# A change to a kernel

A Trainium2 kernel in Tile for eight cores. Each change is traced through the code before it is run; then its result is given, and at the end why.

## The inputs

From the reference program:

~~~python
D_MODEL = 2048
BATCH = 1
SEQ = 512
DEPTH = 1
CHUNK = 64
Q_BLOCK = 128
SB_HEADS = 8
SB_HEAD_DIM = 128
SB_WIDTH = SB_HEADS * SB_HEAD_DIM
SA_HEADS = 8
SA_HEAD_DIM = 128
SA_WIDTH = SA_HEADS * SA_HEAD_DIM
IDX_HEADS = 16
IDX_DIM = 64
TOPK_MAX = 256
RMS_EPS = 1e-6
IN_WIDTH = 4 * SB_WIDTH + 4 * SA_WIDTH + IDX_HEADS * IDX_DIM + IDX_DIM + IDX_HEADS + 2 * D_MODEL
kernel_name = "hybrid_stickbreak_dsa_gated_block"
_drawn_inputs = setup_float32
def setup_float32(seed: int = 0) -> dict:
    key = jax.random.key(0)
    ks = jax.random.split(key, 7)
    x = jax.random.normal(ks[0], (BATCH, SEQ, D_MODEL), jnp.float32)
    norm_gain = 1.0 + 0.01 * jax.random.normal(ks[1], (DEPTH, D_MODEL), jnp.float32)
    w_in = jax.random.normal(ks[2], (DEPTH, D_MODEL, IN_WIDTH), jnp.float32) * D_MODEL ** -0.5
    w_branch_sb = jax.random.normal(ks[3], (DEPTH, SB_WIDTH, D_MODEL), jnp.float32) * SB_WIDTH ** -0.5
    w_branch_sa = jax.random.normal(ks[4], (DEPTH, SA_WIDTH, D_MODEL), jnp.float32) * SA_WIDTH ** -0.5
    w_out = jax.random.normal(ks[5], (DEPTH, D_MODEL, D_MODEL), jnp.float32) * D_MODEL ** -0.5
    final_norm_gain = 1.0 + 0.01 * jax.random.normal(ks[6], (D_MODEL,), jnp.float32)
    return {"x": x, "norm_gain": norm_gain, "w_in": w_in, "w_branch_sb": w_branch_sb,
            "w_branch_sa": w_branch_sa, "w_out": w_out, "final_norm_gain": final_norm_gain}
def setup_float32(seed=0):
    import zlib
    import numpy as np
    out = dict(_drawn_inputs(seed))
    spreads = {}
    factors = {'norm_gain': 3.462, 'final_norm_gain': 5.574}
    for name, (base, spread) in spreads.items():
        noise = np.random.default_rng([zlib.crc32(name.encode()), seed]).standard_normal(out[name].shape)
        drawn = base * np.exp(spread * noise) if base else spread * noise
        out[name] = __import__('jax').numpy.asarray(drawn.astype(out[name].dtype))
    for name, factor in factors.items():
        out[name] = (out[name] * factor).astype(out[name].dtype)
    return out
def setup_inputs():
    return {k: jnp.asarray(v).astype(jnp.bfloat16) for k, v in setup_float32(0).items()}
~~~

## The kernel

This version passes the check below.

~~~python
import numpy as np
import concourse.bass as bass
from concourse import mybir
from concourse.libnrt import PhysicalAddress, get_dma_mask_from_physical
from concourse.masks import make_identity
from concourse.replica_groups import logical_to_physical_core_id
BF = mybir.dt.bfloat16
F32 = mybir.dt.float32
ACT = mybir.ActivationFunctionType
ALU = mybir.AluOpType
AX = mybir.AxisListType
GROUPS = [list(range(8))]
NEG = -1.0e30
GONE = -3.0e38
GONE_T = -2.0e38
def input_shard_spec():
    cols = ("core_a", "core_b", "hbm")
    return {
        "x": (None, cols, None),
        "w_branch_sb": (None, None, cols),
        "w_branch_sa": (None, None, cols),
        "w_out": (None, None, cols),
        "final_norm_gain": (cols,),
    }
def kernel(tc, ins, outs):
    nc = tc.nc
    x, w_in, out = ins["x"][0], ins["w_in"][0], outs[0][0]
    P, S, D, KT = 128, 512, 2048, 16
    wv_all = w_in.rearrange("(k p) c -> p k c", p=P)
    pid_s = nc.sync.partition_id()
    slopes = np.exp2(-(np.arange(8, dtype=np.float32) + 1.0))
    cst_np = np.zeros((8, P, 4), np.float32)
    cst_np[:, :, 0] = slopes[:, None]
    cst_np[:, :, 1] = (64.0 * (np.arange(8) + 1.0))[:, None]
    cst_d = nc.inline_tensor(cst_np, name="percore")
    with tc.sbuf_pool(name="const", bufs=1) as cp, tc.sbuf_pool(name="act", bufs=1) as ap, \
            tc.sbuf_pool(name="wts", bufs=4) as wp, tc.sbuf_pool(name="tmp", bufs=2) as tp, \
            tc.psum_pool(name="mm", bufs=3) as mmp, tc.psum_pool(name="tps", bufs=2) as tpp, \
            tc.psum_pool(name="at", bufs=2) as atp, tc.psum_pool(name="acc", bufs=1) as accp:
        G_SB, G_SA = 9296, 11344
        xown = tp.tile([64, D], BF, name="xown", bufs=1)
        nc.sync.dma_start(out=xown[:], in_=x[:, :])
        gnat = cp.tile([KT, P], BF, name="gnat")
        nc.sync.dma_start(out=gnat[:], in_=ins["norm_gain"][0].rearrange("(k p) -> k p", p=P))
        w_kw = cp.tile([P, KT, 80], BF, name="w_kw")
        nc.sync.dma_start(out=w_kw[:], in_=wv_all[:, :, 9216:9296])
        def load_w(col0, stride=P, after=None):
            t = wp.tile([P, KT, P], BF, tag="w", name="w_in")
            if after is not None:
                nc.gpsimd.tensor_copy(out=t[0:1, 0, 0:1], in_=after)
            nc.sync.dma_start(out=t[:], in_=wv_all[:, :, bass.ds(pid_s * stride + col0, P)])
            return t
        w_qi = wp.tile([P, KT, P], BF, tag="w", name="w_qi")
        def load_qi(k0, k1):
            nc.sync.dma_start(out=w_qi[:, k0:k1, :], in_=wv_all[:, k0:k1, bass.ds(pid_s * P + 8192, P)])
        cst = cp.tile([P, 16], F32, name="cst")
        nc.sync.dma_start(out=cst[:, 0:4], in_=cst_d[bass.ds(pid_s, 1), :, :].rearrange("o p f -> (o p) f"))
        load_qi(0, 4)
        ident = cp.tile([P, P], BF, name="ident")
        make_identity(nc, ident[:])
        ET = mybir.EngineType
        order = tc.manual_schedule(engines={ET.PE, ET.Activation, ET.DVE})
        order.__enter__()
        early = tc.manual_schedule(engines={ET.Pool, ET.SP})
        early.__enter__()
        warm = atp.tile([P, S], F32, tag="at", name="warm")
        def warmup(n):
            for _ in range(n):
                nc.tensor.matmul(warm[:, 0:P], lhsT=ident[:], rhs=ident[:], start=True, stop=True)
        warmup(10)
        xo = cp.tile([P, KT, 64], BF, name="xo")
        xops = [tpp.tile([P, 8, P], BF, tag="tps", name="xops") for _ in range(2)]
        def x_transposes(k0, k1):
            for k in range(k0, k1):
                nc.tensor.transpose(xops[k // 8][:, k % 8, 0:64], xown[:, k * P:(k + 1) * P], ident[0:64, 0:64])
        x_transposes(0, 8)
        nc.vector.tensor_copy(out=xo[:, 0:4, :], in_=xops[0][:, 0:4, 0:64])
        nc.scalar.copy(out=w_qi[0:1, 4, 0:1], in_=xops[0][0:1, 7, 0:1])
        load_qi(4, 8)
        gps = accp.tile([P, 8, P], BF, tag="acc", name="gps")
        nc.tensor.transpose(gps[:, 0, 0:KT], gnat[:], ident[0:KT, 0:KT])
        gT = cp.tile([P, KT], F32, name="gT")
        nc.vector.tensor_copy(out=gT[:], in_=gps[:, 0, 0:KT])
        x_transposes(8, 16)
        xgf = cp.tile([P, KT, 64], F32, tag="t_w_branch_sb", name="xgf")
        xg2 = cp.tile([P, 2, KT, 64], BF, name="xg2")
        for g in range(2):
            ks = slice(8 * g, 8 * g + 8)
            nc.vector.tensor_tensor(out=xgf[:, ks], in0=xops[g][:, :, 0:64],
                                    in1=gT[:, ks].unsqueeze(2).to_broadcast([P, 8, 64]), op=ALU.mult)
            nc.scalar.copy(out=xg2[:, 0, ks], in_=xgf[:, ks])
            if g == 0:
                nc.scalar.copy(out=xo[:, 4:8, :], in_=xops[0][:, 4:8, 0:64])
                nc.scalar.copy(out=w_qi[0:1, 8, 0:1], in_=xo[0:1, 4, 0:1])
                load_qi(8, 12)
        wq2 = cp.tile([P, 2, KT, P], BF, tag="big_e", name="wq2")
        def fold_wq(c):
            for j in range(5):
                if (c, j) == (1, 2):
                    nc.vector.tensor_copy(out=w_qi[0:1, 12, 0:1], in_=wq2[0:1, 1, 4, 0:1])
                    load_qi(12, 16)
                k = 4 * c + j
                if j < 4:
                    nc.vector.tensor_scalar(out=wq2[:, 0, k, :], in0=w_qi[:, k, :], scalar1=gT[:, k:k + 1],
                                            scalar2=None, op0=ALU.mult)
                if j > 0:
                    nc.vector.scalar_tensor_tensor(out=wq2[:, 1, k - 1, :], in0=w_qi[:, k - 1, :],
                                                   scalar=gT[:, k - 1:k], in1=wq2[:, 0, k - 1, :], op0=ALU.mult,
                                                   op1=ALU.subtract)
        fold_wq(0)
        nc.vector.tensor_copy(out=xo[:, 8:16, :], in_=xops[1][:, :, 0:64])
        xR = cp.tile([P, 4, 8, 4, 64], BF, tag="big_d", name="xR")
        xov = xo[:].rearrange("p (c k) f -> p c (k f)", c=4)
        with tc.collective(replica_groups=GROUPS, shared_outs=[xR[:]], sems=4, stream="x") as cc:
            def send_x(c):
                return cc.remote_dma_broadcast_einops(xR[:, c].rearrange("p r k f -> p r (k f)"), xov[:, c],
                                                      remote_sem=cc.sems[c], repeat="R p f -> S p R f")
            inc = [send_x(0), send_x(1)]
            identf = cp.tile([P, P], F32, name="identf")
            make_identity(nc, identf[:])
            onesf = cp.tile([P, P], F32, name="onesf")
            nc.gpsimd.memset(onesf[:], 1.0)
            epst = cp.tile([P, 16], F32, name="epst")
            nc.gpsimd.memset(epst[:], -0.5)
            dist = cp.tile([P, S], F32, name="dist")
            nc.gpsimd.iota(dist[:], pattern=[[-1, S]], base=384, channel_multiplier=1,
                           allow_small_or_imprecise_dtypes=True)
            kio = cp.tile([64, S], F32, name="kio")
            nc.gpsimd.iota(kio[:], pattern=[[1, S]], base=0, channel_multiplier=0, allow_small_or_imprecise_dtypes=True)
            nv = cp.tile([64, S], F32, name="nv")
            nc.gpsimd.tensor_scalar(out=nv[:], in0=kio[:], scalar1=cst[0:64, 1:2], scalar2=None, op0=ALU.is_ge)
            inc += [send_x(2), send_x(3)]
            nc.gpsimd.tensor_tensor(out=xg2[:, 1], in0=xgf[:], in1=xg2[:, 0], op=ALU.subtract)
            for c in range(4):
                cc.wait_inc(cc.sems[c], inc[c], acquire=[xR[:, c]])
        def xr(k):
            return xR[:, k // 4, :, k % 4, :]
        xT = cp.tile([P, KT, S], BF, tag="big_b", name="xT")
        def gain_x(k, eng):
            dst = xT[:, k, :].rearrange("p (r f) -> p r f", r=8)
            if eng == "v":
                nc.vector.tensor_scalar(out=dst, in0=xr(k), scalar1=gT[:, k:k + 1], scalar2=None, op0=ALU.mult)
            else:
                nc.scalar.activation(out=dst, in_=xr(k), func=ACT.Copy, scale=gT[:, k:k + 1])
        ssq_t = cp.tile([64, 16], F32, name="ssq")
        ssq = ssq_t[:, 0:1]
        sq = cp.tile([64, D], BF, tag="t_w_branch_sa", name="sq")
        nc.scalar.activation(out=sq[:], in_=xown[:], func=ACT.Square, accum_out=ssq)
        ms_t = cp.tile([64, 16], F32, name="ms")
        ms = ms_t[:, 0:1]
        rso_t = cp.tile([64, 16], F32, name="rso")
        rso = rso_t[:, 0:1]
        dg = cp.tile([64, 64], F32, name="dg")
        fold_wq(1)
        nc.vector.tensor_scalar(out=ms, in0=ssq, scalar1=1.0 / D, scalar2=1e-6, op0=ALU.mult, op1=ALU.add)
        nc.gpsimd.tensor_tensor(out=rso, in0=ms, in1=epst[0:64, 0:1], op=ALU.pow)
        kst = ap.tile([P, 8, 2, 64], BF, name="kst")
        nc.gpsimd.memset(kst[64:128, :, 1, :], 0.0)
        w_ksb = wp.tile([P, KT, P], BF, tag="w", name="w_in")
        nc.vector.tensor_copy(out=w_ksb[0:1, 0, 0:1], in_=wq2[0:1, 1, 7, 0:1])
        nc.sync.dma_start(out=w_ksb[:], in_=wv_all[:, :, bass.ds(pid_s * P + 1024, P)])
        fold_wq(2)
        nc.vector.tensor_scalar(out=dg[:], in0=identf[0:64, 0:64], scalar1=rso, scalar2=None, op0=ALU.mult)
        gain_x(2, "v")
        gain_x(3, "v")
        fold_wq(3)
        for c in range(4):
            gain_x(4 * c, "a")
            gain_x(4 * c + 1, "a")
        bias = cp.tile([P, S], F32, name="bias")
        nc.scalar.activation(out=bias[:], in_=dist[:], func=ACT.Abs, scale=cst[:, 0:1])
        esel = cp.tile([P, P], BF, name="esel")
        nc.gpsimd.tensor_scalar(out=esel[:], in0=ident[:], scalar1=NEG, scalar2=None, op0=ALU.mult)
        ipair = cp.tile([P, 64], F32, name="ipair")
        nc.gpsimd.tensor_tensor(out=ipair[:], in0=identf[:, 0:64], in1=identf[:, 64:128], op=ALU.add)
        mneg = cp.tile([64, S], F32, name="mneg")
        nc.gpsimd.tensor_scalar(out=mneg[:], in0=nv[:], scalar1=NEG, scalar2=None, op0=ALU.mult)
        warmup(15)
        pk = atp.tile([P, S], F32, tag="at", name="pk")
        def pk_half(l, k0=0, k1=KT):
            for k in range(k0, k1):
                nc.tensor.matmul(pk[0:80, 0:64], lhsT=w_kw[:, k, :], rhs=xg2[:, l, k, :],
                                 start=(l == 0 and k == 0), stop=(l == 1 and k == KT - 1))
        ps_qi = mmp.tile([P, S], F32, tag="mm", name="ps_qi")
        def qi_chunk(c):
            for k in range(4 * c, 4 * c + 4):
                for l in range(2):
                    nc.tensor.matmul(ps_qi[:], lhsT=wq2[:, l, k, :], rhs=xr(k), start=(k == 0 and l == 0),
                                     stop=(k == KT - 1 and l == 1))
        pk_half(0, 0, 8)
        qi_chunk(0)
        qi_chunk(1)
        pk_half(0, 8, KT)
        qi_chunk(2)
        pk_half(1)
        rown = cp.tile([P, 64], F32, name="rown")
        rps = atp.tile([P, S], F32, tag="at", name="rps")
        nc.tensor.matmul(rps[:, 0:64], lhsT=onesf[0:64, :], rhs=dg[:], start=True, stop=True)
        nc.vector.tensor_copy(out=rown[:], in_=rps[:, 0:64])
        kf = ap.tile([64, 64], F32, name="kf")
        nc.vector.tensor_tensor(out=kf[:], in0=pk[0:64, 0:64], in1=rown[0:64, :], op=ALU.mult)
        khl = ap.tile([64, 2, 64], BF, name="khl")
        nc.vector.tensor_copy(out=khl[:, 0, :], in_=kf[:])
        nc.vector.tensor_tensor(out=khl[:, 1, :], in0=kf[:], in1=khl[:, 0, :], op=ALU.subtract)
        wT = ap.tile([P, 2, 64], F32, name="wT")
        for d in range(2):
            nc.vector.tensor_copy(out=wT[64:80, d, :], in_=pk[64:80, 0:64])
        for k in (6, 7, 10, 11):
            gain_x(k, "v")
        qi_chunk(3)
        qhl = ap.tile([P, 2, S], BF, name="qhl")
        nc.scalar.copy(out=qhl[:, 0, :], in_=ps_qi[:])
        nc.vector.tensor_tensor(out=qhl[:, 1, :], in0=ps_qi[:], in1=qhl[:, 0, :], op=ALU.subtract)
        gain_x(14, "v")
        gain_x(15, "v")
        rbc4 = cp.tile([P, 8, 64], F32, name="rbc4")
        rbc = rbc4[:].rearrange("p r f -> p (r f)")
        qst = ap.tile([P, 8, 2, 64], BF, name="qst")
        xresT = cp.tile([P, 2, 8, 64], BF, name="xresT")
        with tc.collective(replica_groups=GROUPS, shared_outs=[qst[:], kst[:], rbc4[:], xresT[:]], sems=4,
                           stream="idx") as cc:
            i3 = cc.remote_dma_broadcast_einops(rbc4[:], rown[:], remote_sem=cc.sems[2], repeat="R p f -> S p R f")
            i1 = cc.remote_dma_broadcast_einops(kst[64:128, :, 0, :], khl[:, 0, :], remote_sem=cc.sems[0],
                                                repeat="R p f -> S p R f")
            i1 += cc.remote_dma_broadcast_einops(kst[0:64], khl[:], remote_sem=cc.sems[0],
                                                 repeat="R p l f -> S p R l f")
            i2 = 0
            for l in range(2):
                for h in range(2):
                    i2 += cc.remote_dma_broadcast_einops(
                        qst[l * 64:(l + 1) * 64, :, h, :],
                        qhl[h * 64:(h + 1) * 64, l, :].rearrange("p (s f) -> p s f", s=8),
                        remote_sem=cc.sems[1], rearrange="R p S f -> S p R f")
            cc.wait_inc(cc.sems[0], i1, acquire=[kst[:]])
            cc.wait_inc(cc.sems[1], i2, acquire=[qst[:]])
            cc.wait_inc(cc.sems[2], i3, acquire=[rbc4[:]])
            i4 = sum(cc.remote_dma_broadcast_einops(xresT[:, j], xo[:].rearrange("p (s j) f -> p j s f", s=8)[:, j],
                                                    remote_sem=cc.sems[3], rearrange="R p S f -> S p R f")
                     for j in range(2))
            cc.wait_inc(cc.sems[3], i4, acquire=[xresT[:]])
        early.__exit__(None, None, None)
        gate_mark = qhl[0:1, 1, 0:1]
        w_qsb = load_w(0, after=gate_mark)
        w_v = cp.tile([P, KT, 2, P], BF, tag="big_c", name="w_v")
        nc.gpsimd.tensor_copy(out=w_v[0:1, 0, 0, 0:1], in_=gate_mark)
        nc.sync.dma_start(out=w_v[:, :, 0, :], in_=wv_all[:, :, bass.ds(pid_s * P + 2048, P)])
        nc.gpsimd.tensor_copy(out=w_v[0:1, 0, 1, 0:1], in_=gate_mark)
        nc.sync.dma_start(out=w_v[:, :, 1, :], in_=wv_all[:, :, bass.ds(pid_s * P + 6144, P)])
        w_zsb = load_w(3072, after=gate_mark)
        w_ksa = load_w(5120, after=gate_mark)
        w_qsa = load_w(4096)
        w_zsa = load_w(7168)
        wg = [load_w((G_SB if i < 2 else G_SA) + (i % 2) * P, stride=256) for i in range(4)]
        clock = [0.0]
        deferred = []
        def defer(us, fn):
            deferred.append((clock[0] + us, len(deferred), fn))
        def run_deferred():
            while True:
                due = sorted([d for d in deferred if d[0] <= clock[0]])
                if not due:
                    return
                deferred.remove(due[0])
                due[0][2]()
        def scaled(ps, out_ap, scale=1.0):
            raw = tp.tile([P, S], F32, tag="raw", name="raw")
            nc.scalar.activation(out=raw[:], in_=ps[:], func=ACT.Copy, scale=scale)
            nc.gpsimd.tensor_tensor(out=out_ap, in0=raw[:], in1=rbc, op=ALU.mult)
        def proj(w, name, done):
            ps = mmp.tile([P, S], F32, tag="mm", name="ps_" + name)
            for k in range(KT):
                nc.tensor.matmul(ps[:], lhsT=w[:, k, :], rhs=xT[:, k, :], start=(k == 0), stop=(k == KT - 1))
                yield 0.262
            done(ps)
        HS = 128.0 ** -0.5
        res = {}
        def qk(w, name, scale):
            t = ap.tile([P, S], BF, name=name)
            res[name] = t
            return proj(w, name, lambda ps: scaled(ps, t[:], scale))
        def zproj(w, name):
            t = ap.tile([P, S], F32, name=name)
            res[name] = t
            def done(ps):
                zt = tp.tile([P, S], F32, tag="e0", name="zt")
                scaled(ps, zt[:])
                def act():
                    th = tp.tile([P, S], F32, tag="zth", name="zth")
                    nc.scalar.activation(out=th[:], in_=zt[:], func=ACT.Tanh, scale=0.5)
                    nc.gpsimd.tensor_tensor(out=th[:], in0=th[:], in1=zt[:], op=ALU.mult)
                    nc.gpsimd.tensor_tensor(out=t[:], in0=th[:], in1=zt[:], op=ALU.add)
                defer(2.0, act)
            return proj(w, name, done)
        gts = [ap.tile([P, 2, S], F32, name="gt%d" % b) for b in range(2)]
        def gate(i):
            t = gts[i // 2][:, i % 2, :]
            def done(ps):
                nc.vector.tensor_tensor(out=t, in0=ps[:], in1=rbc, op=ALU.mult)
                defer(1.5, lambda: nc.scalar.activation(out=t, in_=t, func=ACT.Tanh, scale=0.5))
            return proj(wg[i], "g%d" % i, done)
        v = ap.tile([P, 4, 2, P], BF, name="v")
        rstd = cp.tile([P, 16], F32, name="rstd")
        def vproj():
            for tp2 in range(2):
                ps = mmp.tile([P, 2, 256], F32, tag="mm", name="ps_v")
                for tt in range(2):
                    t = tp2 * 2 + tt
                    for k in range(KT):
                        nc.tensor.matmul(ps[:, tt, :], lhsT=xT[:, k, t * P:(t + 1) * P],
                                         rhs=w_v[:, k, :, :].rearrange("p a b -> p (a b)"),
                                         start=(k == 0), stop=(k == KT - 1))
                        yield 0.131
                for tt in range(2):
                    t = tp2 * 2 + tt
                    nc.scalar.activation(out=v[:, t, :, :].rearrange("p a b -> p (a b)"), in_=ps[:, tt, :],
                                         func=ACT.Copy, scale=rstd[:, t:t + 1])
        queue = [qk(w_ksb, "k_sb", 1.0), qk(w_qsb, "q_sb", HS), vproj(), zproj(w_zsb, "z_sb"),
                 qk(w_ksa, "k_sa", 1.0), qk(w_qsa, "q_sa", HS), zproj(w_zsa, "z_sa"),
                 gate(0), gate(1), gate(2), gate(3)]
        queue_left = [len(queue)]
        def fill(us):
            end = clock[0] + us
            while clock[0] < end - 0.01:
                if not queue:
                    clock[0] = end
                    run_deferred()
                    return
                try:
                    clock[0] += next(queue[0])
                except StopIteration:
                    queue.pop(0)
                run_deferred()
        def fill_until(n):
            while len(queue) > n:
                try:
                    clock[0] += next(queue[0])
                except StopIteration:
                    queue.pop(0)
                run_deferred()
        fill(2.6)
        wtp = atp.tile([P, S], F32, tag="at", name="wtp")
        nc.tensor.transpose(wtp[:, 0:16], wT[64:80, :, :].rearrange("p a b -> p (a b)"), identf[64:80, 64:80])
        wsel = ap.tile([P, 8], F32, name="wsel")
        wtv = wtp[:, 0:16].rearrange("p (j h) -> p j h", h=2)
        nc.vector.tensor_copy(out=wsel[0:64, :], in_=wtv[0:64, :, 0])
        nc.vector.tensor_copy(out=wsel[64:128, :], in_=wtv[64:128, :, 1])
        accs = ap.tile([P, S], F32, name="accs")
        for j in range(8):
            dp = atp.tile([P, S], F32, tag="at", name="dp")
            lq = qst[:, j, :, :].rearrange("p a b -> p (a b)")
            nc.tensor.matmul(dp[:], lhsT=lq, rhs=kst[:, :, 0, :], start=True, stop=False)
            nc.tensor.matmul(dp[:], lhsT=lq, rhs=kst[:, :, 1, :], start=False, stop=True)
            rl = tp.tile([P, S], F32, tag="rl", name="rl")
            nc.scalar.activation(out=rl[:], in_=dp[:], func=ACT.Relu)
            if j == 0:
                nc.vector.tensor_scalar(out=accs[:], in0=rl[:], scalar1=wsel[:, 0:1], scalar2=None, op0=ALU.mult)
            else:
                nc.vector.scalar_tensor_tensor(out=accs[:], in0=rl[:], scalar=wsel[:, j:j + 1], in1=accs[:],
                                               op0=ALU.mult, op1=ALU.add)
            fill(0.2)
        fill(1.6)
        sps = accp.tile([64, S], F32, tag="acc", name="sps")
        nc.tensor.matmul(sps[:], lhsT=ipair[:], rhs=accs[:], start=True, stop=True)
        for t in range(4):
            rsc = tp.tile([P, P], F32, tag="rsc", name="rsc")
            nc.vector.tensor_tensor_reduce(out=rsc[:], in0=rbc[:, t * P:(t + 1) * P], in1=identf[:], scale=1.0,
                                           scalar=0.0, op0=ALU.mult, op1=ALU.add, accum_out=rstd[:, t:t + 1])
        work = ap.tile([64, S], F32, name="work")
        nc.vector.tensor_tensor(out=work[:], in0=sps[:], in1=mneg[:], op=ALU.add)
        def topk_round():
            m8 = tp.tile([64, 8], F32, tag="m8", name="m8")
            nc.vector.max(out=m8[:], in_=work[:])
            nc.vector.match_replace(out=work[:], in_to_replace=m8[:], in_values=work[:], imm_value=GONE)
        osb = accp.tile([P, S], F32, tag="acc", name="osb")
        wts = {}
        def pv_transpose(pt, t, eng):
            tps = tpp.tile([P, 4, P], BF, tag="tps", name="ptps")
            for kb in range(t + 1):
                nc.tensor.transpose(tps[:, kb, :], pt[:, kb * P:(kb + 1) * P], ident[:])
            pT = tp.tile([P, 4, P], BF, tag="pT", name="pT")
            if eng == "a":
                nc.scalar.copy(out=pT[:, 0:t + 1, :], in_=tps[:, 0:t + 1, :])
            else:
                nc.vector.tensor_copy(out=pT[:, 0:t + 1, :], in_=tps[:, 0:t + 1, :])
            return pT
        def pv(pT, t, b, ops):
            for kb in range(t + 1):
                nc.tensor.matmul(ops[:, t * P:(t + 1) * P], lhsT=v[:, kb, b, :], rhs=pT[:, kb, :], start=(kb == 0),
                                 stop=(kb == t))
        def sb_first(t):
            n = (t + 1) * P
            zp = atp.tile([P, S], F32, tag="at", name="zp")
            nc.tensor.matmul(zp[:, 0:n], lhsT=res["q_sb"][:, t * P:(t + 1) * P], rhs=res["k_sb"][:, 0:n], start=True,
                             stop=True)
            kp = tp.tile([P, S], F32, tag="kp", name="kp")
            nc.scalar.activation(out=kp[:, 0:n], in_=zp[:, 0:n], func=ACT.Sigmoid, scale=-1.0)
            sg = tp.tile([P, S], F32, tag="sg", name="sg")
            nc.scalar.activation(out=sg[:, 0:n], in_=zp[:, 0:n], func=ACT.Sigmoid)
            for m, other in ((kp, 1.0), (sg, 0.0)):
                nc.gpsimd.affine_select(out=m[:, n - P:n], in_=m[:, n - P:n], pattern=[[-1, P]],
                                        compare_op=ALU.is_gt, fill=other, base=0, channel_multiplier=1)
            wts[t] = (kp, sg)
        def sb_scan(t):
            n = (t + 1) * P
            kp, sg = wts[t]
            af = tp.tile([P, S], F32, tag="af", name="af")
            nc.gpsimd.memset(af[:, n - 1:n], 1.0)
            nc.vector.tensor_tensor_scan(out=af[:, 0:n - 1][:, ::-1], data0=kp[:, 1:n][:, ::-1],
                                         data1=kp[:, 1:n][:, ::-1], initial=1.0, op0=ALU.mult, op1=ALU.bypass)
            wt = tp.tile([P, S], BF, tag="wt", name="wt")
            nc.gpsimd.tensor_tensor(out=wt[:, 0:n], in0=sg[:, 0:n], in1=af[:, 0:n], op=ALU.mult)
            wts[t] = wt
        def sb_last(t):
            pT = pv_transpose(wts[t], t, "a")
            fill(0.8)
            pv(pT, t, 0, osb)
        gob = cp.tile([P, 2, 8, S], BF, tag="big_d", name="gob")
        gosb, gosa = gob[:, 0], gob[:, 1]
        def sb_send():
            go_sb = ap.tile([P, S], BF, name="go_sb")
            nc.vector.scalar_tensor_tensor(out=go_sb[:], in0=osb[:], scalar=0.25, in1=res["z_sb"][:], op0=ALU.mult,
                                           op1=ALU.mult)
            with tc.collective(replica_groups=GROUPS, shared_outs=[gosb], sems=1, stream="osb") as cc:
                i1 = cc.remote_dma_broadcast_einops(gosb, go_sb[:], remote_sem=cc.sems[0], repeat="R p f -> S p R f")
                cc.wait_inc(cc.sems[0], i1, acquire=[gosb])
        def exp_table():
            dummy = tp.tile([1, 16], F32, tag="dummy", name="dummy")
            nc.scalar.activation(out=dummy[:], in_=epst[0:1, :], func=ACT.Exp)
        frs = {1: cp.tile([P, 2, 8, 129], F32, name="fr1")}
        plan = {4: [(sb_first, 0)], 5: [(sb_first, 1)], 6: [(sb_scan, 0), (sb_scan, 1), (sb_first, 2)],
                7: [(sb_last, 0)], 8: [(sb_scan, 2), (sb_first, 3), (sb_last, 1)], 10: [(sb_scan, 3), (sb_last, 2)],
                13: [(sb_last, 3)], 15: [(exp_table,)]}
        for i in range(16):
            topk_round()
            fill(1.5)
            for f, *args in plan.get(i, []):
                f(*args)
        msk = ap.tile([64, S], BF, name="msk")
        nc.vector.scalar_tensor_tensor(out=msk[:], in0=work[:], scalar=GONE_T, in1=nv[:], op0=ALU.is_gt, op1=ALU.max)
        mk = cp.tile([P, 9, S], BF, tag="big_e", name="mk")
        with tc.collective(replica_groups=GROUPS, shared_outs=[mk[:]], sems=1, stream="mask") as cc:
            i1 = cc.remote_dma_broadcast_einops(mk[0:64, 1:9, :], msk[:], remote_sem=cc.sems[0],
                                                repeat="R p f -> S p R f")
            i1 += cc.remote_dma_broadcast_einops(mk[64:128, 0:8, :], msk[:], remote_sem=cc.sems[0],
                                                 repeat="R p f -> S p R f")
            cc.wait_inc(cc.sems[0], i1, acquire=[mk[:]])
        sb_send()
        wb = []
        for nm in ("w_branch_sb", "w_branch_sa"):
            t = cp.tile([P, 8, 256], BF, tag="t_" + nm, name=nm)
            nc.gpsimd.tensor_copy(out=t[0:1, 0, 0:1], in_=gate_mark)
            nc.sync.dma_start(out=t[:], in_=ins[nm][0].rearrange("(k p) c -> p k c", p=P))
            wb.append(t)
        wo = cp.tile([P, KT, 256], BF, tag="big_c", name="wo")
        nc.sync.dma_start(out=wo[:], in_=ins["w_out"][0].rearrange("(k p) c -> p k c", p=P))
        fg = cp.tile([P, 256], BF, name="fg")
        nc.gpsimd.tensor_copy(out=fg[0:1, 0:1], in_=gate_mark)
        nc.sync.dma_start(out=fg[:], in_=ins["final_norm_gain"][:].partition_broadcast(P))
        fill(3.0)
        mrall = cp.tile([P, 4, 8, 2, P], BF, tag="big_a", name="mrall")
        for h in range(4):
            nc.vector.tensor_copy(out=mrall[0:1, h, 0, 0, 0:1], in_=msk[0:1, 0:1])
        for t in range(2):
            nc.vector.tensor_copy(out=frs[1][0:1, t, 0, 0:1], in_=msk[0:1, 0:1])
        osa = accp.tile([P, S], F32, tag="acc", name="osa")
        sa = {}
        def sa_logits(t):
            n = (t + 1) * P
            lp = atp.tile([P, S], F32, tag="at", name="lp")
            nc.tensor.matmul(lp[:, 0:n], lhsT=res["q_sa"][:, t * P:(t + 1) * P], rhs=res["k_sa"][:, 0:n], start=True,
                             stop=False)
            nc.tensor.matmul(lp[:, 0:n], lhsT=esel[:], rhs=mk[:, 2 * t + 1, 0:n], start=False, stop=True)
            lg = tp.tile([P, S], F32, tag="af", name="lg")
            mxt = tp.tile([P, 1], F32, tag="mxt", name="mxt")
            nc.vector.tensor_tensor_reduce(out=lg[:, 0:n], in0=lp[:, 0:n], in1=bias[:, 384 - P * t:384 - P * t + n],
                                           scale=1.0, scalar=GONE, op0=ALU.subtract, op1=ALU.max, accum_out=mxt[:])
            nmx = tp.tile([P, 1], F32, tag="nmx", name="nmx")
            nc.vector.tensor_scalar(out=nmx[:], in0=mxt[:], scalar1=-1.0, scalar2=None, op0=ALU.mult)
            pe = tp.tile([P, S], BF, tag="pe", name="pe")
            sm = tp.tile([P, 1], F32, tag="sm", name="sm")
            nc.scalar.activation(out=pe[:, 0:n], in_=lg[:, 0:n], func=ACT.Exp, bias=nmx[:], accum_out=sm[:])
            sa[t] = (pe, sm)
        def sa_norm(t):
            n = (t + 1) * P
            pe, sm = sa[t]
            rs = tp.tile([P, 1], F32, tag="rs", name="rs")
            nc.vector.reciprocal(out=rs[:], in_=sm[:])
            p2 = tp.tile([P, S], BF, tag="p2", name="p2")
            nc.vector.tensor_scalar(out=p2[:, 0:n], in0=pe[:, 0:n], scalar1=rs[:], scalar2=None, op0=ALU.mult)
            sa[t] = p2
        sa_logits(0)
        sa_logits(1)
        fill(1.6)
        sa_norm(0)
        sa_logits(2)
        sa_norm(1)
        pT0 = pv_transpose(sa[0], 0, "v")
        fill(0.5)
        sa_logits(3)
        pT1 = pv_transpose(sa[1], 1, "v")
        pv(pT0, 0, 1, osa)
        sa_norm(2)
        fill(1.0)
        pv(pT1, 1, 1, osa)
        pT2 = pv_transpose(sa[2], 2, "v")
        sa_norm(3)
        fill(1.0)
        pv(pT2, 2, 1, osa)
        pT3 = pv_transpose(sa[3], 3, "v")
        fill(0.8)
        pv(pT3, 3, 1, osa)
        go_sa = ap.tile([P, S], BF, name="go_sa")
        nc.vector.scalar_tensor_tensor(out=go_sa[:], in0=osa[:], scalar=0.25, in1=res["z_sa"][:], op0=ALU.mult,
                                       op1=ALU.mult)
        with tc.collective(replica_groups=GROUPS, shared_outs=[gosa], sems=1, stream="osa") as cc:
            i1 = cc.remote_dma_broadcast_einops(gosa, go_sa[:], remote_sem=cc.sems[0], repeat="R p f -> S p R f")
            cc.wait_inc(cc.sems[0], i1, acquire=[gosa])
        frs[0] = cp.tile([P, 2, 8, 129], F32, tag="big_e", name="fr0")
        fill_until(0)
        fill(5.0)
        dummy_s = tp.tile([1, 16], F32, tag="dummy", name="dummy_s")
        nc.scalar.activation(out=dummy_s[:], in_=onesf[0:1, 0:16], func=ACT.Sqrt)
        parts = {}
        def branch(b, q):
            ts = slice(q * P, (q + 1) * P)
            ps = mmp.tile([P, S], F32, tag="mm", name="ps_y")
            pv2 = ps[:, 0:256].rearrange("p (d f) -> p d f", d=2)
            for dt in range(2):
                for r in range(8):
                    nc.tensor.matmul(pv2[:, dt, :], lhsT=wb[b][:, r, dt * P:(dt + 1) * P], rhs=gob[:, b, r, ts],
                                     start=(r == 0), stop=(r == 7))
            t1 = tp.tile([P, 2, P], F32, tag="t%d" % b, name="t%d" % b, bufs=3 if b == 0 else 2)
            nc.vector.scalar_tensor_tensor(out=t1[:], in0=gts[b][:, :, ts], scalar=1.0, in1=pv2, op0=ALU.add,
                                           op1=ALU.mult)
            parts[b, q] = t1
        def mix(q):
            mx = ap.tile([P, 2, P], BF, name="mx%d" % q)
            nc.vector.tensor_tensor(out=mx[:], in0=parts[0, q][:], in1=parts[1, q][:], op=ALU.add)
            mr = mrall[:, q]
            with tc.collective(replica_groups=GROUPS, shared_outs=[mr], sems=1, stream="mx%d" % q) as cc:
                i1 = cc.remote_dma_broadcast_einops(mr.rearrange("p r a b -> p r (a b)"),
                                                    mx[:].rearrange("p a b -> p (a b)"), remote_sem=cc.sems[0],
                                                    repeat="R p f -> S p R f")
                cc.wait_inc(cc.sems[0], i1, acquire=[mr])
        pouts = {}
        cuts = [[(0, 256)], [(0, 128), (128, 256)], [(0, 128), (128, 256)], [(0, 128), (128, 192), (192, 256)]]
        def out_part(t, i, pool, tag):
            c0, c1 = cuts[t][i]
            ps = pool.tile([P, S], F32, tag=tag, name="ps_o")
            po = ps[:, 0:c1 - c0]
            for k in range(KT):
                nc.tensor.matmul(po, lhsT=mrall[:, t, k // 2, k % 2, :], rhs=wo[:, k, c0:c1], start=(k == 0),
                                 stop=(k == KT - 1))
                d = k - 4
                if d in (0, 1) and max(c0, d * P) < min(c1, d * P + P):
                    a, b = max(c0, d * P), min(c1, d * P + P)
                    nc.tensor.matmul(ps[:, a - c0:b - c0],
                                     lhsT=xresT[:, d, 2 * t:2 * t + 2, :].rearrange("p r f -> p (r f)"),
                                     rhs=ident[:, a - d * P:b - d * P], start=False, stop=False)
            pouts[t, i] = po
        eps8 = cp.tile([P, 4, 24], F32, name="eps8")
        for i in range(4):
            nc.gpsimd.memset(eps8[:, i, :], D * 1e-6 / (8 * (i + 1)))
        sts = [ap.tile([P, 129], F32, name="st%d" % t) for t in range(4)]
        sqs = {t: ap.tile([P, len(cuts[t])], F32, name="sq%d" % t) for t in range(1, 4)}
        frq = {t: ap.tile([P, 8, len(cuts[t])], F32, name="frq%d" % t) for t in range(1, 4)}
        sqo = ap.tile([P, 256], BF, name="sqo")
        sos = ap.tile([P, 4, 16], F32, name="sos")
        ros = ap.tile([P, 4, 16], F32, name="ros")
        s8 = ap.tile([P, 24], F32, name="s8")
        ots = [wp.tile([P, 8, 256], BF, tag="w", name="ot%d" % t) for t in range(4)]
        def squares(t, i, acc):
            c0, c1 = cuts[t][i]
            nc.scalar.activation(out=sqo[:, 0:c1 - c0], in_=pouts[t, i], func=ACT.Square, accum_out=acc)
        def weighted(t, i, st):
            c0, c1 = cuts[t][i]
            nc.vector.tensor_tensor(out=st.bitcast(BF)[:, c0:c1], in0=pouts[t, i], in1=fg[:, c0:c1], op=ALU.mult)
        def finish_stat(t):
            parts = frs[0][:, 0, :, 128] if t == 0 else frq[t][:].rearrange("p r a -> p (r a)")
            n = len(cuts[t])
            nc.vector.tensor_tensor_reduce(out=s8[:, 0:8 * n], in0=parts, in1=eps8[:, n - 1, 0:8 * n], scale=1.0,
                                           scalar=0.0, op0=ALU.add, op1=ALU.add, accum_out=sos[:, t, 0:1])
        def finish_root(t):
            nc.scalar.activation(out=sos[:, t, 1:2], in_=sos[:, t, 0:1], func=ACT.Sqrt, scale=1.0 / D)
        def finish_recip(t):
            nc.vector.reciprocal(out=ros[:, t, 0:1], in_=sos[:, t, 1:2])
        halves = [(0, 2, 3), (3, 7, 8)]
        pieces = [[(0, 6, 8)], halves, halves, [(0, 2, 2), (2, 4, 5), (5, 7, 8)]]
        def finish_scale(t, between=()):
            between = iter(between)
            ro, ot = ros[:, t, 0:1], ots[t]
            frb = frs[t // 2][:, t % 2].bitcast(BF)
            for lo, mid, hi in pieces[t]:
                for a in range(lo, mid, 2):
                    nc.vector.tensor_scalar(out=ot[:, a:a + 2], in0=frb[:, a:a + 2, 0:256], scalar1=ro, scalar2=None,
                                            op0=ALU.mult)
                    next(between, lambda: None)()
                if mid < hi:
                    nc.scalar.activation(out=ot[:, mid:hi], in_=frb[:, mid:hi, 0:256], func=ACT.Copy, scale=ro)
                nc.sync.dma_start(out=out[t * P:(t + 1) * P, lo * 256:hi * 256],
                                  in_=ot[:, lo:hi].rearrange("p a b -> p (a b)"))
        for q in range(3):
            branch(0, q)
            branch(1, q)
            mix(q)
        def routes(arm):
            me = arm.logical % 8
            phys = [logical_to_physical_core_id(arm.logical - me + r, arm.node_id_4, trn_type="TRN2")
                    for r in range(8)]
            masks = [get_dma_mask_from_physical(p, phys[0]) for p in phys]
            return me, masks, [bin(m).count("1") for m in masks], PhysicalAddress.from_phys(phys[0],
                                                                                           node_id=arm.node_id_4)
        def send(cc, dst, src, arr, loc, mask, pa):
            cc.remote_dma(dst, src, remote_sem=cc.sems[arr], pid=pa.pnc, routing_id=pa.rid, dma_engine_mask=mask,
                          local_sem=cc.sems[loc])
        def parts_of(r, lanes):
            return max(1, max(lanes[1:]) // lanes[r])
        out_part(0, 0, atp, "at")
        squares(0, 0, sts[0][:, 128:129])
        weighted(0, 0, sts[0][:])
        with tc.collective(replica_groups=GROUPS, shared_outs=[frs[0][:, 0]], sems=2, stream="f0") as cc:
            for arm in tc.SwitchCoreId([ET.Pool], n=128):
                me, masks, lanes, pa = routes(arm)
                if me == 0:
                    cc.wait_entry_barrier(synchronizes=[frs[0][:, 0]])
                    nc.gpsimd.tensor_copy(out=frs[0][:, 0, 0, :], in_=sts[0][:])
                    cc.wait_inc(cc.sems[0], sum(parts_of(r, lanes) * lanes[r] for r in range(1, 8)),
                                acquire=[frs[0][:, 0]])
                else:
                    n = parts_of(me, lanes)
                    for i in range(n):
                        ws = slice(i * 129 // n, (i + 1) * 129 // n)
                        send(cc, frs[0][:, 0, me, ws], sts[0][:, ws], 0, 1, masks[me], pa)
                    cc.wait_inc(cc.sems[1], n * lanes[me], acquire_for_writing=[sts[0][:]])
        branch(0, 3)
        branch(1, 3)
        mix(3)
        for t in range(1, 4):
            out_part(t, 0, *((atp, "at") if t < 3 else (accp, "acc")))
            out_part(t, 1, mmp, "mm")
        out_part(3, 2, tpp, "tps")
        frt = [frs[t // 2][:, t % 2] for t in range(4)]
        landing = [frs[0][:, 1], frs[1][:]] + [frq[t][:] for t in range(1, 4)]
        with tc.collective(replica_groups=GROUPS, shared_outs=landing, sems=7, stream="f") as cc, \
                tc.manual_schedule(engines={ET.Pool, ET.SP}):
            for arm in tc.SwitchCoreId([ET.Pool, ET.DVE, ET.Activation, ET.SP], n=128):
                me, masks, lanes, pa = routes(arm)
                if me == 0:
                    cc.wait_entry_barrier(synchronizes=landing)
                    def sq(t, i):
                        squares(t, i, frq[t][:, 0, i:i + 1])
                        if i == len(cuts[t]) - 1:
                            cc.wait_inc(cc.sems[2 + t], sum(lanes[1:]), acquire=[frq[t][:]])
                    def wt(t, i):
                        weighted(t, i, frt[t][:, 0])
                        if i == len(cuts[t]) - 1:
                            cc.wait_inc(cc.sems[t - 1], t * sum(lanes[1:]), acquire=[frt[t]])
                    finish_stat(0)
                    finish_root(0)
                    finish_recip(0)
                    finish_scale(0)
                    for t, i in ((1, 0), (1, 1), (2, 0)):
                        sq(t, i)
                        wt(t, i)
                    sq(2, 1)
                    finish_stat(1)
                    wt(2, 1)
                    finish_root(1)
                    finish_recip(1)
                    finish_scale(1, [lambda: None, lambda: finish_stat(2)])
                    finish_root(2)
                    sq(3, 0)
                    finish_recip(2)
                    sq(3, 1)
                    finish_scale(2, [lambda: None, lambda: sq(3, 2)])
                    wt(3, 0)
                    wt(3, 1)
                    finish_stat(3)
                    wt(3, 2)
                    finish_root(3)
                    finish_recip(3)
                    finish_scale(3)
                else:
                    def forward(t, c0, c1):
                        ws = slice(c0 // 2, c1 // 2)
                        send(cc, frt[t][:, me, ws], sts[t][:, ws], t - 1, 6, masks[me], pa)
                    def tell(t):
                        send(cc, frq[t][:, me], sqs[t][:], 2 + t, 6, masks[me], pa)
                    for i in range(2):
                        squares(1, i, sqs[1][:, i:i + 1])
                        weighted(1, i, sts[1][:])
                    tell(1)
                    forward(1, 0, 256)
                    for t in (2, 3):
                        for i, cut in enumerate(cuts[t]):
                            squares(t, i, sqs[t][:, i:i + 1])
                            if i == len(cuts[t]) - 1:
                                tell(t)
                            weighted(t, i, sts[t][:])
                            forward(t, *cut)
                    cc.wait_inc(cc.sems[6], 9 * lanes[me],
                                acquire_for_writing=[x[t][:] for x in (sts, sqs) for t in range(1, 4)])
        order.__exit__(None, None, None)
~~~

## The check

Each version is built for the chip and then run in the instruction-level simulator with its race detector on. The run must end, and the outputs must be finite and agree with the reference within bounds. A version can fail by a data race, a semaphore race, a deadlock, NaN or inf, wrong values, a read of memory that it has not written, or a refusal by the build. The simulator fills memory that was never written with NaN and refuses most reads of bytes that still belong to an earlier tile. Tile gives a tile its slot at its first write; tiles of one tag take their slots in the order in which the code first writes them, while other ready work may be reordered; a deadlock over slots is found when the kernel is built. The race detector takes semaphore waits and drains, with what follows from them, as order. Queue order serves between TensorE's matmuls and transposes, except in the row-tile case below; on another engine it does not order a compute instruction's write after an earlier compute instruction's read, whatever the distance. It also counts as data races, when nothing orders them, two engines on one PSUM bank and 32-partition quadrant, reads included; two matmuls from different row tiles of one tiling mode into one bank and quadrant; and two Pool instructions in which different Q7 cores both read or both write the same 16 partitions, the cores being counted from each operand's start partition. A wait on an engine's compute instruction covers its earlier compute instructions. Most reads of SBUF or PSUM bytes last written under another tensor's name are refused, padding included.

## Change 1, to the kernel above

~~~diff
--- before.py
+++ after.py
@@ -96,9 +96,11 @@
         wq2 = cp.tile([P, 2, KT, P], BF, tag="big_e", name="wq2")
         def fold_wq(c):
             for j in range(5):
-                if (c, j) == (1, 2):
-                    nc.vector.tensor_copy(out=w_qi[0:1, 12, 0:1], in_=wq2[0:1, 1, 4, 0:1])
+                if (c, j) == (1, 0):
+                    nc.vector.tensor_copy(out=w_qi[0:1, 12, 0:1], in_=wq2[0:1, 1, 3, 0:1])
                     load_qi(12, 16)
+                if (c, j) == (1, 3):
+                    nc.vector.tensor_copy(out=xo[:, 12:16, :], in_=xops[1][:, 4:8, 0:64])
                 k = 4 * c + j
                 if j < 4:
                     nc.vector.tensor_scalar(out=wq2[:, 0, k, :], in0=w_qi[:, k, :], scalar1=gT[:, k:k + 1],
@@ -108,7 +110,8 @@
                                                    scalar=gT[:, k - 1:k], in1=wq2[:, 0, k - 1, :], op0=ALU.mult,
                                                    op1=ALU.subtract)
         fold_wq(0)
-        nc.vector.tensor_copy(out=xo[:, 8:16, :], in_=xops[1][:, :, 0:64])
+        nc.vector.tensor_copy(out=xo[:, 8:12, :], in_=xops[1][:, 0:4, 0:64])
+        fold_wq(1)
         xR = cp.tile([P, 4, 8, 4, 64], BF, tag="big_d", name="xR")
         xov = xo[:].rearrange("p (c k) f -> p c (k f)", c=4)
         with tc.collective(replica_groups=GROUPS, shared_outs=[xR[:]], sems=4, stream="x") as cc:
@@ -151,7 +154,6 @@
         rso_t = cp.tile([64, 16], F32, name="rso")
         rso = rso_t[:, 0:1]
         dg = cp.tile([64, 64], F32, name="dg")
-        fold_wq(1)
         nc.vector.tensor_scalar(out=ms, in0=ssq, scalar1=1.0 / D, scalar2=1e-6, op0=ALU.mult, op1=ALU.add)
         nc.gpsimd.tensor_tensor(out=rso, in0=ms, in1=epst[0:64, 0:1], op=ALU.pow)
         kst = ap.tile([P, 8, 2, 64], BF, name="kst")
~~~

### Trace

1. The diff, hunk by hunk.
 - Hunk 1, inside `fold_wq`: the gate for the last weight quarter moves from (1, 2) to (1, 0). It reads `wq2[0:1, 1, 3, 0:1]` instead of index 4 and still writes `w_qi[0:1, 12, 0:1]`. A new DVE copy at (1, 3) writes `xo[:, 12:16, :]` from PSUM `xops[1][:, 4:8, 0:64]`.
 - Hunk 2: the copy of `xo[:, 8:16, :]` shrinks to 8:12, and `fold_wq(1)` follows it, ahead of the "x" collective.
 - Hunk 3: the old call of `fold_wq(1)`, after `dg` is allocated, goes.
 - No tag, pool, shape or semaphore changes.

2. The loop by hand. `fold_wq(0)` has k = 0, 1, 2, 3, 4. At j=4 it skips the scalar product and runs `wq2[:, 1, k - 1, :]` with k-1 = 3. `fold_wq(1)` has k = 4 to 8. At j=0 it gates, loads and writes `wq2[:, 0, 4]`. At j=3 it copies `xo`, then writes `wq2[:, 0, 7]` and `wq2[:, 1, 6]`. At j=4 it writes only `wq2[:, 1, 7]`, from `w_qi[:, 7]`. Calls 2 and 3 meet neither condition. Each condition therefore fires once.

3. Does the gate read something unwritten? Index 3 of half 1 comes from j=4 of `fold_wq(0)`, which precedes it in the code on DVE. The old index 4 would be unwritten at (1, 0), since it is written at (1, 1), so the changed index is needed and is the right one. Tile puts a semaphore on this same-engine read after write; the Trainium skill's Vector engine page says the DRAIN alone would not make it safe.

4. Does `load_qi(12, 16)` race with anything on `w_qi`? The DMA writes k = 12..15. The only earlier access there is the one-element gate write, which Tile orders as write after write. The readers are `fold_wq(3)` (k = 12..15), later in the code. The concurrent DVE reads touch k = 4..7, which are disjoint bytes. This closes.

5. Are `w_qi[:, 4:8]` present for the earlier call? `load_qi(4, 8)` is issued after the ACT gate copy out of `xops[0][0:1, 7, 0:1]`, well above. DVE now waits for that DMA earlier, inside `fold_wq(1)`, before the `xo` copy.

6. Could this wait close a cycle under the manual schedules? The SP order is loads 0:4, 4:8, 8:12, 12:16, then `w_ksb`. Load 4:8 waits for ACT, which needs the PE transposes into `xops[0]`. Load 8:12 waits for the ACT copy of `xo[:, 4:8, :]`, also fed by `xops[0]`. Load 12:16 waits for DVE at (1, 0), which needs `fold_wq(0)` and load 0:4. None of these waits for the collective, `xR` or `send_x`. In this order DVE reaches (1, 3) after loads 0:4 and 4:8 only. ACT's `xg2` copies need DVE's `xgf`, issued before `fold_wq(0)`. There is no cycle.

7. Is `xo` whole when it is sent? `xov[:, c]` covers k = 4c..4c+3. `send_x(0)` and `send_x(1)` use 0:8, from the DVE and ACT copies above. `send_x(2)` reads 8:12, from the shortened copy. `send_x(3)` reads 12:16, from the copy at (1, 3). That copy is traced inside `fold_wq(1)`, before the `with tc.collective` line, so it precedes the send and Tile sees the dependency. Had the call stayed in its old place, `send_x(3)` would have read unwritten bytes; hunk 2 prevents that. The later reader, the `xresT` send, takes all of `xo` and is further down.

8. Is the new PSUM read legal? `xops[1]` holds BF transposes of k = 8..15 in slots 0..7, so slots 4:8 are k = 12..15, matching `xo` 12:16. `x_transposes(8, 16)` wrote them. Both sides are [128, 4, 64]. The PSUM page allows DVE to read any dtype. The other readers of `xops[1]`, the g=1 multiply and the shortened copy, are also DVE, so no two engines read that bank together. The next users of "tps" are the `ptps` tiles, much later, after the release.

9. What of the removed site? `ms` needs `ssq` from ACT, not the fold. The `w_ksb` gate reads `wq2[0:1, 1, 7, 0:1]`, now written earlier under the same name. `wq2` is the first tile of "big_e", and its successor `mk` is first written after `qi_chunk`. `xgf` and `xg2` are untouched. The stalls only shift time. `qi_chunk(1)` reads `wq2` 4..7, still produced before it.

10. Values: each `wq2` and `xo` element is computed by the same formula from the same sources, only at another moment. No fault stands. The riskiest access is the `send_x(3)` read of `xo[:, 12:16, :]`, closed by `fold_wq(1)` being called ahead of the collective. The forecast is a pass.

Verdict before the run: it passes the check (chance of passing: 93 in 100).

### Result

The version passed the check.

## Why change 1 passed

A near version read memory that it had not written, or went out of bounds:

~~~text
concourse.bass_interp.WorkerFailure: Worker process crashed during simulation: 2 (exit code 1), 3 (exit code 1), 4 (exit code 1)
Worker 2 raised RuntimeError: Attempt to read data for sbuf tensor xo_150 (id: 12) accessed memory that's uninitialized
(The other workers' errors are in this exception's `raised`, and on stderr.)
~~~

From that version to this one:

~~~diff
--- before.py
+++ after.py
@@ -112,4 +112,5 @@
         fold_wq(0)
         nc.vector.tensor_copy(out=xo[:, 8:12, :], in_=xops[1][:, 0:4, 0:64])
+        fold_wq(1)
         xR = cp.tile([P, 4, 8, 4, 64], BF, tag="big_d", name="xR")
         xov = xo[:].rearrange("p (c k) f -> p c (k f)", c=4)
@@ -154,5 +155,4 @@
         rso = rso_t[:, 0:1]
         dg = cp.tile([64, 64], F32, name="dg")
-        fold_wq(1)
         nc.vector.tensor_scalar(out=ms, in0=ssq, scalar1=1.0 / D, scalar2=1e-6, op0=ALU.mult, op1=ALU.add)
         nc.gpsimd.tensor_tensor(out=rso, in0=ms, in1=epst[0:64, 0:1], op=ALU.pow)
~~~

The change could most easily have broken at the fourth chunk of the broadcast. The copy into `xo` ahead of the collective shrinks from `xo[:, 8:16, :]` to `xo[:, 8:12, :]`. The remaining 12:16 moves inside `fold_wq`, under `(c, j) == (1, 3)`, so it runs only when `fold_wq(1)` is called. `send_x(3)` reads `xov[:, 3]`, which is k = 12 to 15.

The added `fold_wq(1)`, before `with tc.collective`, makes that copy precede the send in the code, so Tile orders the read behind it.

In the near version the call stayed after `dg`, below `inc += [send_x(2), send_x(3)]`. Its run stopped with a read of `xo_150` that was "uninitialized". The message names the tensor but no instruction. The code leaves only `send_x(3)` as the reader: 12:16 is the only part of `xo` with no write before the sends, and no other access above the old call reads it. Moving that one call is the whole difference between the two versions.

The rule is that, for most reads, a tile's bytes must be written, in the order the code writes accesses, before the read. Tile's tracking of access history does not make an earlier reader wait for a later writer. The refusal itself comes from the message.

The early call is also safe for the weights: `fold_wq(1)` needs k = 4 to 7, and `load_qi(4, 8)` is issued above it.

On a chip. No chip run of this version is shown, and a pass in the simulator leaves that open.

The trace in hindsight. The forecast was right. Step 7 decided it: it matched `send_x(3)` to k = 12 to 15, found the copy inside `fold_wq(1)` ahead of the collective, and said that the old place of the call would leave those bytes unwritten. The near version's message agrees with that statement. Step 3 rests on Tile adding the wait for the same-engine read; the pass is consistent with that in the simulator. The result also settles, for the build and the simulator, step 6's question of a cycle among the loads and step 8's of PSUM bank sharing.

To carry over. When part of a copy moves into a helper that is called elsewhere, find the call that triggers it and check that this call stands in the code before the first send or read of those slices.
